# A change to a kernel

A Trainium2 kernel in Tile. Each change is traced through the code before it is run; then its result is given, and at the end why.

## The inputs

From the reference program:

~~~python
D_MODEL = 1024
BATCH = 1
SEQ = 512
DEPTH = 2
CTX_LEN = 256
GRID_W = 64
N_BRANCHES = 3
NA_HEADS = 8
NA_HEAD_DIM = 64
NA_WIDTH = NA_HEADS * NA_HEAD_DIM
NA_WIN_H = 8
NA_WIN_W = 16
GM_GROUPS = 4
GM_CHUNK = 128
GM_GROUP_DIM = 128
GM_WIDTH = GM_GROUPS * GM_GROUP_DIM
MLA_HEADS = 8
MLA_Q_RANK = 256
MLA_KV_RANK = 128
MLA_NOPE = 64
MLA_ROPE = 32
MLA_V = 64
MLA_QK = MLA_NOPE + MLA_ROPE
ROPE_AXIS_PAIRS = MLA_ROPE // 4
ROPE_THETA = 10000.0
FFN_HIDDEN = 4 * D_MODEL
Q_BLOCK = 128
NORM_EPS = 1e-6
NEG_INF = -1e30
MOD_SCALE = 0.5
OFF_NA_K = 0
OFF_NA_V = OFF_NA_K + NA_WIDTH
OFF_MLA_CKV = OFF_NA_V + NA_WIDTH
OFF_MLA_KR = OFF_MLA_CKV + MLA_KV_RANK
N_CTX_COLS = OFF_MLA_KR + MLA_ROPE
OFF_NA_Q = N_CTX_COLS
OFF_GM_U = OFF_NA_Q + NA_WIDTH
OFF_GM_V = OFF_GM_U + GM_WIDTH
OFF_MLA_CQ = OFF_GM_V + GM_WIDTH
OFF_GATES = OFF_MLA_CQ + MLA_Q_RANK
N_IN_COLS = OFF_GATES + N_BRANCHES * D_MODEL
DEPTH_2 = 1
MEM_LEN = 256
HEAD_DIM = 64
EPS = 1e-6
SB_HEADS = 8
MEM_HEADS = 4
def setup_inputs(seed=0):
    out = dict(first_inputs(seed))
    for name, value in second_inputs(seed + 1).items():
        if name != "x":
            out[name + "_2"] = value
    return out
def setup_inputs(seed=0):
    import zlib
    import numpy as np
    out = dict(_drawn_inputs(seed))
    spreads = {}
    factors = {'ctx': 3.119,
     'g_norm1': 7.886,
     'g_norm2': 4.118,
     'na_q_gain': 8.0,
     'na_k_gain': 8.0,
     'na_rpb': 8.0,
     'gm_ln_g': 8.0,
     'gm_ln_b': 8.0,
     'gm_b_s': 8.0,
     'mla_cq_gain': 8.0,
     'mla_ckv_gain': 8.0,
     'mla_q_gain': 8.0,
     'mla_k_gain': 8.0,
     'g_mix_2': 6.493,
     'g_mem_2': 8.0,
     'g_q_dil_2': 8.0,
     'g_k_dil_2': 8.0,
     'g_q_mem_2': 8.0,
     'g_k_mem_2': 8.0,
     'b_gate_2': 53.937,
     'g_ffn_2': 64.0}
    for name, (base, spread) in spreads.items():
        noise = np.random.default_rng([zlib.crc32(name.encode()), seed]).standard_normal(out[name].shape)
        drawn = base * np.exp(spread * noise) if base else spread * noise
        out[name] = jnp.asarray(drawn.astype(out[name].dtype))
    for name, factor in factors.items():
        out[name] = (out[name] * factor).astype(out[name].dtype)
    return out
~~~

## The kernel

This version passes the check below. Parts that the changes do not touch are left out, as marked.

~~~python
from contextlib import ExitStack
import numpy as np
import concourse.bass as bass
import concourse.tile as tile
from concourse import mybir
import concourse._compat as _compat
def _warn_once_fixed(msg, *args, **kwargs):
    pass
_compat.warn_once_per_call_stack = _warn_once_fixed
_compat.log.warn_once_per_call_stack = _warn_once_fixed
try:
    import concourse.bass as _b
    _b.log.warn_once_per_call_stack = _warn_once_fixed
except Exception:
    pass
FT = mybir.dt.float32
FR = mybir.dt.float32r
I32 = mybir.dt.int32
U32 = mybir.dt.uint32
AF = mybir.ActivationFunctionType
OP = mybir.AluOpType
AX = mybir.AxisListType
PSUM = bass.MemoryType.PSUM
P = 128
T = 512
C = 256
TC = T + C
D = 1024
EPS = 1e-6
FILL0 = (0, 0, 8)
FILL1 = (2, 2, 8)
# ... lines 32 to 37 stand in the diff
    a = w.reshape(kt, P, M // P, P).transpose(2, 1, 0, 3).reshape(M // P, P, K)
    if K < 1024:
        g = 1024 // K
        n = M // P
        a = a.reshape(n // g, g, P, K).transpose(0, 2, 1, 3).reshape(n // g, P, 1024)
    return a
def pack_tm(w, kk):
    K, W = w.shape
    n = K // (P * kk)
    a = w.reshape(n, kk, P, W).transpose(0, 2, 1, 3).reshape(n, P, kk * W)
    if kk * W < 1024:
        a = np.concatenate([a, np.zeros((n, P, 1024 - kk * W), a.dtype)], axis=2)
    return a
def cols_of(v):
    return np.ascontiguousarray(v.reshape(-1, P).T)
def MARK(nc, name):
    pass
class Vecs:
    def __init__(self):
        self.parts, self.off, self.n = [], {}, 0
    def add(self, name, a):
# ... lines 59 to 64 left out
        self.parts.append(a)
    def array(self):
        return np.ascontiguousarray(np.concatenate(self.parts, axis=1))
class Net:
    def __init__(self, tc, es, ap, voff):
        self.tc, self.nc, self.ap, self.voff = tc, tc.nc, ap, voff
        self.es = es
        self.cpool = es.enter_context(tc.tile_pool(name="cst", bufs=1))
        self.wpool = es.enter_context(tc.tile_pool(name="wts", bufs=2))
        self.spool = es.enter_context(tc.tile_pool(name="sml", bufs=2))
        self.pd = es.enter_context(tc.tile_pool(name="pd", bufs=2, space=PSUM))
        self.pb = es.enter_context(tc.tile_pool(name="pb", bufs=3, space=PSUM))
        self.pg = es.enter_context(tc.tile_pool(name="pg", bufs=1, space=PSUM))
        nc = self.nc
        v = ap["vec"]
        self.npool = es.enter_context(tc.tile_pool(name="nrm", bufs=1))
# ... lines 81 to 83 left out
        self.ident = self.v("ident")
# ... lines 85 to 88 left out
    def bank(self):
        return self.pb.tile([P, 512], FT, name="b")
# ... lines 91 to 103 left out
    def dbl(self):
        return self.pd.tile([P, 1024], FT, name="d")
# ... lines 106 to 111 left out
    def rsqrt(self, dst, ss, n, scale, rows=P):
        nc = self.nc
        a = self.spool.tile([P, 104], FT, name="rq_a")[:rows, :n]
        h = self.spool.tile([P, 104], FT, name="rq_h")[:rows, :n]
        t = self.spool.tile([P, 104], FT, name="rq_t")[:rows, :n]
        V = nc.vector
        V.tensor_scalar(a, ss, scale, EPS, op0=OP.mult, op1=OP.add)
        V.tensor_scalar(t.bitcast(I32), a.bitcast(I32), 1, None, op0=OP.arith_shift_right)
        V.tensor_scalar(dst.bitcast(I32), t.bitcast(I32), -1.0, float(0x5f3759df), op0=OP.mult, op1=OP.add)
        V.tensor_scalar(h, a, -0.5, None, op0=OP.mult)
        for _ in range(3):
            V.tensor_tensor(t, dst, dst, op=OP.mult)
            V.tensor_tensor(t, t, h, op=OP.mult)
            V.scalar_tensor_tensor(dst, t, 1.5, dst, op0=OP.add, op1=OP.mult)
class Stream:
    def __init__(self, net, src, ahead):
        self.n, self.src, self.total = net, src, src.shape[0]
        self.pos = self.done = 0
        self.ahead = ahead
        self.tiles = {}
        self.pool_lo = False
    def _emit(self):
        net, nc, u = self.n, self.n.nc, self.done
        if u % 2 == 0:
            g = min(2, self.total - u)
            self.stage = net.wpool.tile([P, 2, 1024], FT, name="wst")
# ... lines 138 to 141 left out
        hi = net.wpool.tile([P, 1024], FR, name="whi", bufs=3)
        lo = net.wpool.tile([P, 1024], FR, name="wlo", bufs=3)
        net.split(w, hi, lo, pool=self.pool_lo)
# ... lines 145 to 154 left out
def mm3(nc, out, whi, wlo, xhi, xlo, first, last, pin=lambda i: i):
    pin(nc.tensor.matmul(out, whi, xhi, start=first, stop=False))
    nc.tensor.matmul(out, whi, xlo, start=False, stop=False)
    nc.tensor.matmul(out, wlo, xhi, start=False, stop=last)
def gemm_fm(net, ws, m_n, kt, srcs, evac, bank=None, pin=lambda i: i):
    nc = net.nc
    bank = bank or net.any
# ... lines 162 to 192 left out
class SumSq:
    def __init__(self, net, n, pool=None):
        self.net, self.pool, self.n = net, pool or net.npool, n
        self.bufs = 2 if pool else 1
        self.acc = net.npool.tile([P, n], FT, name="sqa%d" % n)
    def add(self, k, src):
# ... lines 199 to 202 left out
        sq = self.pool.tile([P, 512], FT, name="sq", bufs=self.bufs)[:, :self.n]
        nc.scalar.activation(sq, src, AF.Square)
        nc.vector.tensor_tensor(self.acc, self.acc, sq, op=OP.add)
def norm_stat(net, pool, src, n, sq=None):
    nc = net.nc
    nt = n // P
    if sq is None:
        sq = SumSq(net, n)
        for k in range(8):
            sq.add(k, src(k))
    ss = net.bank()
    for j in range(nt):
        nc.tensor.matmul(ss[:, j:j + 1], sq.acc[:, j * P:(j + 1) * P], net.ones[:, 0:1], start=True, stop=True)
    rs = net.spool.tile([P, 4], FT, name="rs")
# ... lines 217 to 221 left out
    nc.tensor.matmul(bc, net.ones, dg, start=True, stop=True)
    return bc
def norm_apply(net, pool, src, n, A, B, hi, lo, bc, ks=range(8)):
# ... lines 225 to 239 left out
def norm_fm(net, pool, src, n, A, B, hi, lo, sq=None):
    norm_apply(net, pool, src, n, A, B, hi, lo, norm_stat(net, pool, src, n, sq))
class Mod:
    def __init__(self, net, ap, tiles, dst):
        self.net, self.ap, self.tiles, self.dst = net, ap, tiles, dst
        self.pos = 0
        self.pool = None
    def stop(self):
        self.pool = None
    def start(self, pool):
        net, nc = self.net, self.net.nc
        self.pool = pool
        self.sb = []
        for i, nm in enumerate(("c", "cc")):
# ... lines 254 to 256 left out
            self.sb.append(s)
    def step(self, n):
        net, nc = self.net, self.net.nc
        if self.pool is None:
            return
        for _ in range(n):
# ... lines 263 to 269 left out
                                                  ap=[[D, P], [P * D, 2], [1, D]]))
            for i in range(2 if both else 1):
                junk = self.pool.tile([P, D], FT, name="mj")
                nc.vector.tensor_tensor_reduce(out=junk, in0=self.w[:, self.pos % 2], in1=self.sb[i], scale=1.0,
                                               scalar=0.0, op0=OP.mult, op1=OP.add,
                                               accum_out=self.dst[i][l][:, j:j + 1])
            self.pos += 1
    def derive(self, l, which, i, out_a, g):
        net, nc = self.net, self.net.nc
        m = self.dst[i][l]
        b = net.v("bmod%d" % l)
        s = slice(which * 8, which * 8 + 8)
        nc.vector.tensor_tensor(m[:, s], m[:, s], b[:, s], op=OP.add)
        if out_a is not None:
# ... lines 284 to 294 stand in the diff
            nc.vector.tensor_tensor_reduce(out=p, in0=src, in1=bias, scale=1.0, scalar=-3e38, op0=OP.add, op1=OP.max,
                                           accum_out=mx)
            src = p
        else:
            nc.vector.tensor_reduce(mx, src, axis=AX.X, op=OP.max)
        nc.vector.tensor_scalar(mx, mx, -scale, None, op0=OP.mult)
        nc.scalar.activation(p, src, AF.Exp, bias=mx, scale=scale, accum_out=sm)
        return p, sm
    def norm(self, p, sm, i):
        net, nc = self.net, self.net.nc
        nc.vector.reciprocal(sm, sm)
        if i % 2:
            nc.scalar.activation(p, p, AF.Copy, scale=sm)
        else:
            nc.vector.tensor_scalar(p, p, sm, None, op0=OP.mult)
# ... lines 310 to 316 stand in the diff
            for j in range(a, e):
                nc.tensor.transpose(b[:, (j - a) * P:(j - a + 1) * P], p[:, j * P:(j + 1) * P], net.ident)
            dst = pT[:, a:e].rearrange("p a b -> p (a b)")
            if a == 0:
                nc.vector.tensor_copy(dst, b[:, :(e - a) * P])
            else:
                nc.scalar.copy(dst, b[:, :(e - a) * P])
        return pT
    def run(self, units):
        n = len(units)
        S = [dict() for _ in range(n)]
        for i in range(n + 3):
            if i < n:
                S[i]["p"], S[i]["sm"], S[i]["W"] = units[i]["score"]()
            if 0 <= i - 1 < n:
                self.norm(S[i - 1]["p"], S[i - 1]["sm"], i)
            if 0 <= i - 2 < n:
                S[i - 2]["pT"] = self.trans(S[i - 2]["p"], S[i - 2]["W"])
            j = i - 3
            if 0 <= j < n and j % 2 == 1:
                units[j]["pv"](S[j - 1]["pT"], S[j]["pT"])
def pv_pair(nc, o, v, pTs, half=64):
    n = len(v)
    for j in range(n):
        for s in range(2):
            nc.tensor.matmul(o[s * 64:s * 64 + 64], v[j][s], pTs[s][:, j], start=j == 0, stop=j == n - 1)
class Block1:
    def __init__(self, net, ws, l, h, nq, y, mod):
        self.net, self.ws, self.l, self.h, self.nq, self.y, self.mod = net, ws, l, h, nq, y, mod
        self.N = nq * P
        self.tc = net.tc
# ... lines 348 to 350 left out
    def srcs(self):
        return [(a[0], a[1], n) for a, n in zip(self.h, (T, C))][:2 if self.nq == 6 else 1]
    def y_out(self, pair, o, n, base):
        nc = self.net.nc
        self.net.split(o[:, :n], self.y[0][:, pair, base:base + n], self.y[1][:, pair, base:base + n])
    def ctx_units(self, pipe, pair, ostate, qk, vget, scale):
        net, nc = self.net, self.net.nc
        units = []
        for t in range(4, 6):
            for s in range(2):
                def score(t=t, s=s):
                    d = net.dbl()
                    qk(d[:, :C], pair * 2 + s, t)
                    p, sm = pipe.softmax(d[:, :C], C, None, scale)
                    return p, sm, C
                def pv(a, b, t=t):
                    if t == 4:
                        ostate["c"] = net.bank()
                    o = ostate["c"]
                    pv_pair(nc, o[:, (t - 4) * P:(t - 3) * P], [[vget(4 + j, pair * 2 + s) for s in range(2)] for j in range(2)],
                            (a, b))
                    if t == 5:
                        self.y_out(pair, o, C, T)
                units.append(dict(score=score, pv=pv))
        return units
    def na(self):
        net, nc, tc, l, ws, nq = self.net, self.net.nc, self.tc, self.l, self.ws, self.nq
        with ExitStack() as es:
            p1 = es.enter_context(tc.tile_pool(name="na1", bufs=1))
            vtm = p1.tile([P, 6, 512], FT, name="vtm")
            kT = p1.tile([P, 4, TC], FT, name="kT")
# ... lines 382 to 385 left out
            with tc.tile_pool(name="na2", bufs=1) as p2:
                raws = {}
                def evac_n(nm, n):
                    raw = p2.tile([P, n, 512], FT, name=nm)
                    ss = p2.tile([P, n * 8], FT, name=nm + "s")
                    rs = p2.tile([P, n * 8], FT, name=nm + "r")
                    raws[nm] = (raw, rs)
                    def f(t, o):
                        sq = p2.tile([P, 512], FT, name="sqh", bufs=2)
                        nc.scalar.copy(raw[:, t], o)
                        nc.scalar.activation(sq, o, AF.Square)
                        nc.vector.tensor_reduce(ss[:, t * 8:t * 8 + 8], sq.rearrange("p (h d) -> p h d", d=64),
                                                axis=AX.X, op=OP.add)
                        self.mod.step(1)
                        if t == n - 1:
                            net.rsqrt(rs, ss, n * 8, 1.0 / 64)
                            for i in range(n):
                                v = raw[:, i].rearrange("p (h d) -> p h d", d=64)
                                nc.vector.tensor_tensor(v, v, rs[:, i * 8:i * 8 + 8, None].to_broadcast([P, 8, 64]),
                                                        op=OP.mult)
# ... lines 406 to 415 left out
                for nm in ("kraw", "qraw"):
                    raw = raws[nm][0]
                    n = 6 if nm == "kraw" else nq
                    for pr in range(4):
                        for a, e in ((0, 4), (4, n)):
# ... lines 421 to 429 left out
                            else:
                                nc.vector.tensor_scalar(qP[:64, 2 * pr, a * P:e * P], b[:64, :w], gqk[:64], None,
                                                        op0=OP.mult)
                                nc.scalar.activation(qP[64:, 2 * pr + 1, a * P:e * P], b[64:, :w], AF.Copy,
                                                     scale=gqk[64:])
            p3 = es.enter_context(tc.tile_pool(name="na3", bufs=1))
# ... lines 436 to 440 left out
            pipe = Pipe(net, p3)
# ... lines 442 to 453 left out
            os = {}
# ... lines 455 to 457 left out
            for pr in range(4):
                for b in range(4):
                    lo, hi = max(0, b - 1), min(4, b + 2)
                    for s in range(2):
                        def score(pr=pr, b=b, s=s, i=i, lo=lo, hi=hi):
                            w = (hi - lo) * P
                            load(i + 2)
                            d = net.dbl()
                            q = qP[:, 2 * pr + s, b * P:(b + 1) * P]
                            nc.tensor.matmul(d[:, 512 - w:512], q, kT[:, pr, lo * P:hi * P], start=True, stop=True)
                            nc.tensor.matmul(d[:, 512:512 + C], q, kT[:, pr, T:], start=True, stop=True)
                            p, sm = pipe.softmax(d[:, 512 - w:512 + C], w + C, bias[i % 3][:, 384 - w:], 1.0)
                            return p, sm, w + C
                        def pv(a, c, pr=pr, b=b, lo=lo, hi=hi):
                            if b == 0:
                                os["x"] = net.bank()
                            ts = list(range(lo, hi)) + [4, 5]
                            pv_pair(nc, os["x"][:, b * P:(b + 1) * P],
                                    [[vtm[:, t, (2 * pr + s) * 64:(2 * pr + s + 1) * 64] for s in range(2)] for t in ts],
                                    (a, c))
                            if b == 3:
                                self.y_out(pr, os["x"], T, 0)
                        units.append(dict(score=score, pv=pv))
                        i += 1
                if nq == 6:
                    def qk(o, hd, t):
                        nc.tensor.matmul(o, qP[:, hd, t * P:(t + 1) * P], kT[:, hd // 2, T:], start=True, stop=True)
                    units += self.ctx_units(pipe, pr, os, qk, lambda t, hd: vtm[:, t, hd * 64:(hd + 1) * 64], 1.0)
            pipe.run(units)
    def mla(self):
        net, nc, tc, l, ws, nq = self.net, self.net.nc, self.tc, self.l, self.ws, self.nq
        sc = 96.0 ** -0.5
        with ExitStack() as es:
            p1 = es.enter_context(tc.tile_pool(name="ml1", bufs=1))
            cqT = p1.tile([P, 2, self.N], FT, name="cqT")
            ckT = p1.tile([P, TC], FT, name="ckT")
            krr = p1.tile([P, 6, 32], FT, name="krr")
            skr = p1.tile([P, 6], FT, name="skr")
# ... lines 496 to 502 left out
            G = nc.gpsimd
            for i in range(2):
                gb = grow[:, i, None, :].to_broadcast([P, 4, 32])
                G.tensor_tensor(tabs[:, 2 * i], C2, gb, op=OP.mult)
                for a in range(2):
                    for hf in range(2):
                        o0 = a * 16 + hf * 8
                        o1 = a * 16 + (1 - hf) * 8
                        G.tensor_tensor(tabs[:, 2 * i + 1, :, o0:o0 + 8], S2[:, :, o0:o0 + 8], gb[:, :, o1:o1 + 8],
                                        op=OP.mult)
            gcol = p1.tile([96, 2], FT, name="gcol")
            nc.vector.tensor_copy(gcol[:, 1:2], net.v("mlq%d" % l)[:96])
            nc.vector.memset(gcol[64:96, 0:1], 1.0)
            nc.vector.tensor_tensor(gcol[:64, 0:1], net.v("mlq%d" % l)[:64], net.v("mlk%d" % l)[:64], op=OP.mult)
            nc.vector.tensor_copy(gcol[:64, 1:2], gcol[:64, 0:1])
            def rope(out, src, t, i, nh):
                c = tabs[:, 2 * i, t, None, :].to_broadcast([P, nh, 32])
                s = tabs[:, 2 * i + 1, t, None, :].to_broadcast([P, nh, 32])
                tmp = p1.tile([P, 4, 32], FT, name="rtmp", bufs=2)[:, :nh]
                for a in range(2):
                    for hf in range(2):
                        o0 = a * 16 + hf * 8
                        o1 = a * 16 + (1 - hf) * 8
                        G.tensor_tensor(tmp[:, :, o0:o0 + 8], src[:, :, o1:o1 + 8], s[:, :, o0:o0 + 8], op=OP.mult)
                G.tensor_tensor(out, src, c, op=OP.mult)
                G.tensor_tensor(out, out, tmp, op=OP.add)
            with tc.tile_pool(name="ml2", bufs=1) as p2:
                cr = p2.tile([P, 6, 416], FT, name="cr")
                ss = p2.tile([P, 12], FT, name="css")
                rs = p2.tile([P, 12], FT, name="crs")
                nc.vector.memset(ss, 1.0)
                def evac(t, o):
# ... lines 535 to 537 left out
                    nc.scalar.activation(j[:, :P], o[:, :P], AF.Square, accum_out=ss[:, t:t + 1])
                    nc.scalar.activation(j[:, :32], o[:, P:160], AF.Square, accum_out=skr[:, t:t + 1])
                    if w == 416:
                        nc.scalar.activation(j, o[:, 160:416], AF.Square, accum_out=ss[:, 6 + t:7 + t])
                    if t < 4:
                        rope(krr[:, t:t + 1], cr[:, t:t + 1, P:160], t, 1, 1)
                    else:
                        G.tensor_tensor(krr[:, t], cr[:, t, P:160], grow[:, 1], op=OP.mult)
                gemm_tm(net, ws, 8, 2, 416, self.stat, [416] * nq + [256] * (6 - nq), evac)
                nc.vector.tensor_scalar(ss[:, 6:], ss[:, 6:], 0.5, None, op0=OP.mult)
                net.rsqrt(rs, ss, 12, 1.0 / P)
                for t in range(6):
                    nc.vector.tensor_scalar(cr[:, t, :P], cr[:, t, :P], rs[:, t:t + 1], None, op0=OP.mult)
                    if t < nq:
                        nc.vector.tensor_scalar(cr[:, t, 160:], cr[:, t, 160:], rs[:, 6 + t:7 + t], None, op0=OP.mult)
                for c0, dst, g, n in ((0, ckT, net.v("mlckv%d" % l), 6), (160, cqT[:, 0], net.v("mlcq%d" % l, 0, 1), nq),
                                      (288, cqT[:, 1], net.v("mlcq%d" % l, 1, 2), nq)):
                    for a, e in ((0, 4), (4, n)):
                        if e <= a:
                            continue
                        b = net.bank()
# ... lines 559 to 658 stand in the diff
            p1 = es.enter_context(tc.tile_pool(name="gm1", bufs=1))
            vg = p1.tile([P, 4, self.N], FT, name="vg")
            ug = p1.tile([P, 4, self.N], FT, name="ug")
            vn = p1.tile([P, nq, 512], FT, name="vn")
            wsT = p1.tile([P, 4, P], FT, name="wsT")
            nc.sync.dma_start(wsT, net.ap["gmws"][l])
            rows = p1.tile([P, 3, 512], FT, name="grows")
            gr = net.ap["gmrow"]
            nc.sync.dma_start(rows, bass.AP(tensor=gr.tensor, offset=gr.offset + l * 1536, ap=[[0, P], [512, 3], [1, 512]]))
            def nat(a):
                return a.rearrange("p (b r c) -> p b r c", b=4, r=8, c=16)
            def evac_to(dst):
                def f(m, ps):
                    o = dst[:, m, :T].rearrange("p (r b c) -> p b r c", b=4, r=8, c=16)
                    for b in range(4):
                        nc.scalar.activation(o[:, b], nat(ps[0])[:, b], AF.Gelu)
                    if nq == 6:
                        nc.scalar.activation(dst[:, m, T:], ps[1], AF.Gelu)
                    self.mod.step(1)
                return f
            gemm_fm(net, ws, 4, 8, self.srcs(), evac_to(vg))
            for t in range(nq):
                b = net.bank()
                for j in range(4):
                    nc.tensor.transpose(b[:, j * P:(j + 1) * P], vg[:, j, t * P:(t + 1) * P], net.ident)
                st = net.spool.tile([P, 6], FT, name="bst")
                mv = net.spool.tile([P, 2], FT, name="bmv")
                rs = net.spool.tile([P, 1], FT, name="brs")
                nc.vector.bn_stats(st, b)
                nc.vector.bn_aggr(mv, st)
                net.rsqrt(rs, mv[:, 1:2], 1, 1.0)
                nc.vector.tensor_scalar(vn[:, t], b, mv[:, 0:1], rs, op0=OP.subtract, op1=OP.mult)
# ... lines 691 to 693 left out
            for g in range(4):
                for a, e in ((0, 4), (4, nq)):
                    if e <= a:
                        continue
                    w = (e - a) * P
                    b = net.bank()
# ... lines 700 to 703 left out
                    nc.vector.tensor_tensor(y.rearrange("p (t q) -> p t q", q=P),
                                            b[:, :w].rearrange("p (t q) -> p t q", q=P),
                                            rows[:, 2, None, g * P:(g + 1) * P].to_broadcast([P, e - a, P]), op=OP.add)
# ... lines 707 to 713 left out
def ffn(net, ws, srcs, hb, x, gt, pl, after, mod, sqs):
    nc = net.nc
    nt = 32 // hb
    N = sum(s[2] for s in srcs)
    for bk in range(nt):
        hid = [pl.tile([P, hb, N], FR, name=nm, bufs=2) for nm in ("hdh", "hdl")]
# ... lines 720 to 731 left out
        for s in srcs:
            hs.append((hid[0][:, :, a:a + s[2]], hid[1][:, :, a:a + s[2]], s[2]))
            a += s[2]
        def ev2(m, ps):
            for i, o in enumerate(ps):
                xt = x[i][:, m]
                if after is not None and bk == nt - 1 and i == 0:
                    after(m, o, gt[i][:, m:m + 1], xt)
                else:
                    nc.vector.scalar_tensor_tensor(xt, o, gt[i][:, m:m + 1], xt, op0=OP.mult, op1=OP.add)
                    if bk == nt - 1:
                        sqs[i].add(m, xt)
        gemm_fm(net, ws, 8, hb, hs, ev2)
def gates(net, ws, srcs, bias, pl, gsig, fill, tick, ln=False):
    nc = net.nc
    cnt = [0]
    N = sum(q[2] for q in srcs)
    def bank():
# ... lines 750 to 756 stand in the diff
            nc.scalar.activation(d, o, AF.Exp if ln else AF.Tanh, scale=-1.0 if ln else 0.5, **b)
        if ln:
            nc.vector.tensor_scalar(s, s, 1.0, None, op0=OP.add)
            nc.vector.reciprocal(s, s)
        nc.sync.dma_start(gsig[:, m, :N], s)
        tick()
    gemm_fm(net, ws, 8, 8, srcs, ev, bank)
def prods(net, ws, br, gsig, ysrc, kt, N, dst, out, ln=False):
    nc, tc = net.nc, net.tc
    with tc.tile_pool(name="mg%d" % br, bufs=1) as pl:
        ld = {}
        def load(m):
            if m < 8:
                ld[m] = [pl.tile([P, N], FT, name="msig", bufs=4)]
                nc.sync.dma_start(ld[m][0], gsig[:, m, :N])
                if br:
                    ld[m].append(pl.tile([P, N], FT, name="mprev", bufs=4))
                    nc.sync.dma_start(ld[m][1], dst[:, m, :N])
        def prod(m, ps):
# ... lines 776 to 778 left out
            for i, o in enumerate(ps):
# ... lines 780 to 783 left out
            if br < 2:
                nc.sync.dma_start(dst[:, m, :N], s)
# ... lines 786 to 790 left out
class Block2:
    def __init__(self, net, ws, h, y):
        self.net, self.ws, self.h, self.y, self.tc = net, ws, h, y, net.tc
    def stick(self):
        net, nc, tc, ws, h = self.net, self.net.nc, self.tc, self.ws, self.h
        with ExitStack() as es:
            p1 = es.enter_context(tc.tile_pool(name="sb1", bufs=1))
            kP = p1.tile([P, 8, T], FT, name="skP")
            qT = p1.tile([P, 4, T], FT, name="sqT")
            vtm = p1.tile([P, 4, 512], FT, name="svt")
            nc.gpsimd.memset(kP, 0.0)
            srcs = [(h[0], h[1], T)]
            def evq(m, ps):
                nc.scalar.activation(qT[:, m], ps[0], AF.Copy, scale=0.125)
# ... lines 805 to 815 left out
            p2 = es.enter_context(tc.tile_pool(name="sb2", bufs=1))
            units = [(pr, kt) for pr in range(4) for kt in range(3, -1, -1)]
            n = len(units)
            S = [dict() for _ in units]
            acc = {}
            os = {}
# ... lines 822 to 824 left out
            def s1(i):
# ... lines 826 to 833 left out
                sp = v2(p2.tile([P, 1024], FT, name="ssp", bufs=2), w)
# ... lines 835 to 842 left out
            def s2(i):
                pr, kt = units[i]
                w = S[i]["w"]
                sp = S[i]["sp"]
# ... lines 847 to 863 left out
            def s3(i):
# ... lines 865 to 868 left out
                for s in range(2):
                    hd = 2 * pr + s
# ... lines 871 to 873 left out
                for s in range(2 if kt < 3 else 0):
                    hd = 2 * pr + s
# ... lines 876 to 886 left out
    def dil(self):
        net, nc, tc, ws, h = self.net, self.net.nc, self.tc, self.ws, self.h
        with ExitStack() as es:
            p1 = es.enter_context(tc.tile_pool(name="dl1", bufs=1))
            qP = p1.tile([P, 12, T], FT, name="dqP")
            kT = p1.tile([P, 6, T], FT, name="dkT")
            vtm = p1.tile([P, 4, 768], FT, name="dvt")
# ... lines 894 to 896 left out
            with tc.tile_pool(name="dl2", bufs=1) as p2:
                stat = lambda t, k: (h[0][:, k, t::4], h[1][:, k, t::4])
                raws = []
                ss = p2.tile([P, 2, 4, 12], FT, name="dss")
                rs = p2.tile([P, 2, 4, 12], FT, name="drs")
                for i in range(2):
                    raw = p2.tile([P, 4, 768], FT, name="draw%d" % i)
                    raws.append(raw)
                    for hf in range(2):
                        def ev(t, o, raw=raw, hf=hf, i=i):
                            sq = p2.tile([P, 384], FT, name="dsq", bufs=2)
                            nc.vector.tensor_copy(raw[:, t, hf * 384:hf * 384 + 384], o)
                            nc.scalar.activation(sq, o, AF.Square)
                            nc.vector.tensor_reduce(ss[:, i, t, hf * 6:hf * 6 + 6], sq.rearrange("p (h d) -> p h d", d=64),
                                                    axis=AX.X, op=OP.add)
# ... lines 912 to 930 left out
            p3 = es.enter_context(tc.tile_pool(name="dl3", bufs=1))
            pipe = Pipe(net, p3)
# ... lines 933 to 944 left out
            os = {}
            i = 0
            for jp in range(2):
                for r in range(4):
                    for s in range(2):
                        def score(j=2 * jp + s, r=r, i=i):
                            load(i + 3)
                            d = net.dbl()
                            rr = slice(r * P, (r + 1) * P)
                            nc.tensor.matmul(d[:, :512], qP[:, j, rr], kT[:, j // 2], start=True, stop=True)
                            nc.tensor.matmul(d[:, 512:640], qP[:, 4 + j, rr], kT[:, 2 + j // 2, rr], start=True, stop=True)
                            nc.tensor.matmul(d[:, 640:768], qP[:, 8 + j, rr], kT[:, 4 + j // 2, rr], start=True, stop=True)
                            p, sm = pipe.softmax(d[:, :768], 768, bias.pop(i), 1.0)
                            return p, sm, 768
                        def pv(a, c, jp=jp, r=r):
                            if r == 0:
                                os["x"] = net.bank()
                            o = os["x"]
                            vs = []
                            for blk, t in enumerate([0, 1, 2, 3, r, r]):
                                g = max(0, blk - 3)
                                vs.append([vtm[:, t, (4 * g + 2 * jp + s) * 64:(4 * g + 2 * jp + s + 1) * 64] for s in range(2)])
                            pv_pair(nc, o[:, r * P:(r + 1) * P], vs, (a, c))
                            if r == 3:
                                ov = o.rearrange("p (r i) -> p r i", r=4)
                                net.split(ov, self.y[0][:, jp].rearrange("p (i r) -> p r i", r=4),
                                          self.y[1][:, jp].rearrange("p (i r) -> p r i", r=4))
# ... lines 972 to 974 left out
    def mem(self):
        net, nc, tc, ws, h = self.net, self.net.nc, self.tc, self.ws, self.h
        with ExitStack() as es:
            p1 = es.enter_context(tc.tile_pool(name="me1", bufs=1))
# ... lines 979 to 983 left out
            with tc.tile_pool(name="me2", bufs=1) as p2:
# ... lines 985 to 987 left out
                with tc.tile_pool(name="me3", bufs=1) as p3:
# ... lines 989 to 994 left out
                    def f(t, o):
                        nc.vector.tensor_copy(raw[:, t], o)
                        j = p2.tile([P, P], FT, name="ej", bufs=2)
                        for hd in range(4):
                            c = base + 4 * t + hd
                            nc.scalar.activation(j, o[:, hd * P:(hd + 1) * P], AF.Square, accum_out=ss[:, c:c + 1])
# ... lines 1001 to 1028 left out
                    def score(hd=hd, t=t):
                        d = net.dbl()
                        nc.tensor.matmul(d[:, :C], qT[:, hd, t * P:(t + 1) * P], kT[:, hd], start=True, stop=True)
                        p, sm = pipe.softmax(d[:, :C], C, None, sc)
                        return p, sm, C
                    def pv(a, c, hd=hd, t=t):
                        if t == 1:
                            os["x"] = net.bank()
                        o = os["x"]
                        for i, pt in enumerate((a, c)):
                            tt = t - 1 + i
                            for j in range(2):
                                nc.tensor.matmul(o[:, tt * P:(tt + 1) * P], vtm[:, j, hd * P:(hd + 1) * P], pt[:, j],
                                                 start=j == 0, stop=j == 1)
                        if t == 3:
                            net.split(o, self.y[0][:, hd], self.y[1][:, hd])
# ... lines 1045 to 1065 left out
def decode(net, p2, sv, ixf, t0, nt, outs, side=lambda: None):
    nc = net.nc
    V = nc.vector
# ... lines 1069 to 1071 left out
    def tile(name, w=16, dt=FT, bufs=1):
        return p2.tile([P, 24, w], dt, name=name, bufs=bufs)[:, :n]
# ... lines 1074 to 1094 left out
    V.tensor_tensor(gt, gt, gs.to_broadcast([P, n, 16]), op=OP.mult)
# ... lines 1096 to 1121 left out
    for src, dst in zip(res, outs if t0 or SP < P else ()):
# ... lines 1123 to 1128 left out
def peer_route(net, ws, h, gdram, early, sparse):
    nc, tc = net.nc, net.tc
    V, G = nc.vector, nc.gpsimd
    with ExitStack() as es:
        p1 = es.enter_context(tc.tile_pool(name="pr1", bufs=1))
# ... lines 1134 to 1142 left out
        with tc.tile_pool(name="pr2", bufs=1) as p2:
# ... lines 1144 to 1182 left out
        p3 = es.enter_context(tc.tile_pool(name="pr3", bufs=1))
# ... lines 1184 to 1207 left out
class Sparse:
    def __init__(self, net, h, pl):
        self.net, self.pl, self.pos, self.queue = net, pl, 0, []
# ... lines 1211 to 1224 left out
    def pairs(self, i1, i2, gt):
        V = self.net.nc.vector
# ... lines 1227 to 1229 left out
        for _ in range(n):
# ... lines 1231 to 1236 left out
        net, j = self.net, i % P
# ... lines 1238 to 1256 left out
        net, nc = self.net, self.net.nc
# ... lines 1258 to 1266 left out
    def __init__(self, net, wp, h, adram, pl):
        self.net, self.wp, self.h, self.adram, self.pl = net, wp, h, adram, pl
        self.m, self.lim = 0, NS * NB - TAIL
    def step(self, n, pin=lambda i: i):
        net, nc, h = self.net, self.net.nc, self.h
# ... lines 1272 to 1283 left out
def peer_mix(net, ws, h, x, gdram, adram, early, sparse, out):
    nc, tc = net.nc, net.tc
    nb = P // NB
    with tc.tile_pool(name="pm", bufs=1) as pl:
# ... lines 1288 to 1337 left out
def program(tc, ap, voff, out, upto=99):
    nc = tc.nc
    with ExitStack() as es:
        pass
        net = Net(tc, es, ap, voff)
# ... lines 1343 to 1345 left out
        hcp = hcs.enter_context(tc.tile_pool(name="hcp", bufs=1))
# ... lines 1347 to 1362 left out
        def normx(l, w, xs, h, pl, sqs=(None, None), bcs=None):
# ... lines 1364 to 1375 left out
        with tc.tile_pool(name="pro", bufs=1) as pl:
# ... lines 1377 to 1412 left out
        for l in range(L):
# ... lines 1414 to 1416 left out
            with ExitStack() as ls:
# ... lines 1418 to 1423 left out
                sgp = ls.enter_context(tc.tile_pool(name="sgp", bufs=1)) if l else None
# ... lines 1425 to 1433 left out
                with ExitStack() as ms:
                    if l == 0:
                        mod.start(ms.enter_context(tc.tile_pool(name="modp", bufs=1)))
# ... lines 1437 to 1445 left out
                sgp = sgp or ls.enter_context(tc.tile_pool(name="sgp", bufs=1))
# ... lines 1447 to 1525 left out
        with tc.tile_pool(name="n1p", bufs=1) as pl:
# ... lines 1527 to 1566 left out
        with tc.tile_pool(name="n1p", bufs=1) as pl:
# ... lines 1568 to 1605 left out
    units = []
# ... lines 1607 to 1622 left out
    wuq, wukv, gmws = [], [], []
    for l in range(L):
        W = f["w_in"][l]
        units += [pack_tm(W[:, 0:512], 2), pack_tm(W[:, 512:1024], 2), pack_tm(W[:, 1184:1696], 2)]
        G = W[:, 2976:]
# ... lines 1628 to 1659 left out
    W = f["w_in_2"][0]
    G = f["w_gate_2"][0]
# ... lines 1662 to 1727 left out
    ar, voff, _ = prepare(inputs)
# ... lines 1729 to 1739 left out
~~~

## The check

Each version is built for the chip and then run in the instruction-level simulator with its race detector on. The run must end, and the outputs must be finite and agree with the reference within bounds. A version can fail by a data race, a semaphore race, a deadlock, NaN or inf, wrong values, a read of memory that it has not written, or a refusal by the build. The simulator fills memory that was never written with NaN and refuses most reads of bytes that still belong to an earlier tile. Tile gives a tile its slot at its first write; tiles of one tag take their slots in the order in which the code first writes them, while other ready work may be reordered; a deadlock over slots is found when the kernel is built.

## Change 1, to the kernel above

~~~diff
--- before.py
+++ after.py
@@ -32,6 +32,7 @@
 FILL2 = (4, 2, 5)
 NEG = -1e30
 L = 2
+MSTEP = 4
 def pack_fm(w):
     K, M = w.shape
     kt = K // P
@@ -284,11 +285,11 @@
             nc.vector.scalar_tensor_tensor(out_a, m[:, s], 1.0, g, op0=OP.add, op1=OP.mult)
         return m[:, s]
 class Pipe:
-    def __init__(self, net, pool):
-        self.net, self.pool = net, pool
+    def __init__(self, net, pool, sp=4, pt=4):
+        self.net, self.pool, self.sp, self.pt = net, pool, sp, pt
     def softmax(self, src, W, bias, scale):
         net, nc = self.net, self.net.nc
-        p = self.pool.tile([P, 768], FT, name="sp", bufs=4)[:, :W]
+        p = self.pool.tile([P, 768], FT, name="sp", bufs=self.sp)[:, :W]
         mx = net.spool.tile([P, 1], FT, name="mx", bufs=4)
         sm = net.spool.tile([P, 1], FT, name="sm", bufs=4)
         if bias is not None:
@@ -310,7 +311,7 @@
     def trans(self, p, W):
         net, nc = self.net, self.net.nc
         nb = W // P
-        pT = self.pool.tile([P, 6, P], FT, name="pT", bufs=4)
+        pT = self.pool.tile([P, 6, P], FT, name="pT", bufs=self.pt)
         for a in range(0, nb, 4):
             e = min(nb, a + 4)
             b = net.bank()
@@ -559,100 +560,114 @@
                         for t in range(a, e):
                             nc.tensor.transpose(b[:, (t - a) * P:(t - a + 1) * P], cr[:, t, c0:c0 + P], net.ident)
                         nc.scalar.activation(dst[:, a * P:e * P], b[:, :(e - a) * P], AF.Copy, scale=g)
-            for hf in range(2):
-                MARK(nc, "mla-proj")
-                with ExitStack() as e2:
-                    p3 = e2.enter_context(tc.tile_pool(name="ml3", bufs=1))
-                    qT = p3.tile([P, 4, self.N], FT, name="qT")
-                    kT = p3.tile([P, 4, TC], FT, name="mkT")
-                    vtm = p3.tile([P, 6, 4, 64], FT, name="mv")
-                    with tc.tile_pool(name="ml4", bufs=1) as p4:
-                        kraw = p4.tile([P, 6, 4, 96], FT, name="kraw2")
-                        qraw = p4.tile([P, nq, 4, 96], FT, name="qraw2")
-                        ss = p4.tile([P, 48], FT, name="hss")
-                        rs = p4.tile([P, 48], FT, name="hrs")
-                        nr = 24 + 4 * nq
-                        wq = p4.tile([P, 2, 384], FT, name="wq")
-                        nc.sync.dma_start(wq, net.ap["wuq"][l, :, :, hf * 384:hf * 384 + 384])
-                        wk = p4.tile([P, 512], FT, name="wk")
-                        nc.sync.dma_start(wk, net.ap["wukv"][l, :, hf * 512:hf * 512 + 512])
-                        for t in range(6):
-                            o = net.bank()
-                            nc.tensor.matmul(o, ckT[:, t * P:(t + 1) * P], wk, start=True,
-                                             stop=True)
-                            ov = o.rearrange("p (h c) -> p h c", c=P)
-                            nc.vector.tensor_copy(kraw[:, t, :, :64], ov[:, :, :64])
-                            nc.scalar.copy(vtm[:, t], ov[:, :, 64:])
-                            sq = p4.tile([P, 4, 96], FT, name="hsq", bufs=2)
-                            nc.scalar.activation(sq[:, :, :64], ov[:, :, :64], AF.Square)
-                            nc.vector.tensor_reduce(ss[:, 4 * t:4 * t + 4], sq[:, :, :64], axis=AX.X, op=OP.add)
-                            nc.vector.tensor_scalar(ss[:, 4 * t:4 * t + 4], ss[:, 4 * t:4 * t + 4], skr[:, t:t + 1], None,
-                                                    op0=OP.add)
-                        for t in range(nq):
-                            o = net.bank()[:, :384]
-                            for k in range(2):
-                                nc.tensor.matmul(o, cqT[:, k, t * P:(t + 1) * P], wq[:, k],
-                                                 start=k == 0, stop=k == 1)
-                            sq = p4.tile([P, 4, 96], FT, name="hsq", bufs=2)
-                            nc.scalar.copy(qraw[:, t].rearrange("p h c -> p (h c)"), o)
-                            nc.scalar.activation(sq.rearrange("p h c -> p (h c)"), o, AF.Square)
-                            nc.vector.tensor_reduce(ss[:, 24 + 4 * t:28 + 4 * t], sq, axis=AX.X, op=OP.add)
-                        net.rsqrt(rs[:, :nr], ss[:, :nr], nr, 1.0 / 96)
-                        for t in range(6):
-                            r = rs[:, 4 * t:4 * t + 4, None]
-                            nc.vector.tensor_tensor(kraw[:, t, :, :64], kraw[:, t, :, :64], r.to_broadcast([P, 4, 64]),
-                                                    op=OP.mult)
-                            G.tensor_tensor(kraw[:, t, :, 64:], krr[:, t, None, :].to_broadcast([P, 4, 32]),
-                                            r.to_broadcast([P, 4, 32]), op=OP.mult)
-                            if t < nq:
-                                nc.vector.tensor_tensor(qraw[:, t], qraw[:, t],
-                                                        rs[:, 24 + 4 * t:28 + 4 * t, None].to_broadcast([P, 4, 96]),
-                                                        op=OP.mult)
-                                if t < 4:
-                                    rope(qraw[:, t, :, 64:], qraw[:, t, :, 64:], t, 0, 4)
-                        for hd in range(4):
-                            for raw, dst, n in ((kraw, kT, 6), (qraw, qT, nq)):
-                                for a, e in ((0, 4), (4, n)):
-                                    if e <= a:
-                                        continue
-                                    b = net.bank()
-                                    for t in range(a, e):
-                                        nc.tensor.transpose(b[:96, (t - a) * P:(t - a + 1) * P], raw[:, t, hd], net.ident)
-                                    w = (e - a) * P
-                                    if raw is kraw:
-                                        nc.vector.tensor_copy(dst[:96, hd, a * P:e * P], b[:96, :w])
-                                    else:
-                                        nc.scalar.activation(dst[:96, hd, a * P:e * P], b[:96, :w], AF.Copy,
-                                                             scale=gcol[:, a // 4:a // 4 + 1])
-                    MARK(nc, "mla-att")
-                    pipe = Pipe(net, e2.enter_context(tc.tile_pool(name="ml5", bufs=1)))
-                    units = []
-                    os = {}
-                    for pr in range(2):
-                        for t in range(4):
-                            for s in range(2):
-                                def score(pr=pr, t=t, s=s):
-                                    hd = 2 * pr + s
-                                    d = net.dbl()
-                                    q = qT[:96, hd, t * P:(t + 1) * P]
-                                    nc.tensor.matmul(d[:, :512], q, kT[:96, hd, :T], start=True, stop=True)
-                                    nc.tensor.matmul(d[:, 512:TC], q, kT[:96, hd, T:], start=True, stop=True)
-                                    p, sm = pipe.softmax(d[:, :TC], TC, None, sc)
-                                    return p, sm, TC
-                                def pv(a, c, pr=pr, t=t):
-                                    if t == 0:
-                                        os["x"] = net.bank()
-                                    pv_pair(nc, os["x"][:, t * P:(t + 1) * P],
-                                            [[vtm[:, j, 2 * pr + s] for s in range(2)] for j in range(6)], (a, c))
-                                    if t == 3:
-                                        self.y_out(2 * hf + pr, os["x"], T, 0)
-                                units.append(dict(score=score, pv=pv))
-                        if nq == 6:
-                            def qk(o, hd, t):
-                                hd = hd % 4
-                                nc.tensor.matmul(o, qT[:96, hd, t * P:(t + 1) * P], kT[:96, hd, T:], start=True, stop=True)
-                            units += self.ctx_units(pipe, 2 * hf + pr, os, qk, lambda t, hd: vtm[:, t, hd % 4], sc)
-                    pipe.run(units)
+            p3 = es.enter_context(tc.tile_pool(name="ml3", bufs=1))
+            nr = 12 + 2 * nq
+            def proj(pp, S):
+                qT = S["q"] = p3.tile([P, 2, self.N], FT, name="qT", bufs=2)
+                kT = S["k"] = p3.tile([P, 2, TC], FT, name="mkT", bufs=2)
+                vtm = S["v"] = p3.tile([P, 6, 2, 64], FT, name="mv", bufs=2)
+                kraw = p3.tile([P, 6, 2, 96], FT, name="kraw2")
+                qraw = p3.tile([P, nq, 2, 96], FT, name="qraw2")
+                ss = p3.tile([P, 24], FT, name="hss")
+                rs = p3.tile([P, 24], FT, name="hrs")
+                wq = p3.tile([P, 2, 192], FT, name="wq")
+                nc.sync.dma_start(wq, net.ap["wuq"][l, :, :, pp * 192:pp * 192 + 192])
+                wk = p3.tile([P, 256], FT, name="wk")
+                nc.sync.dma_start(wk, net.ap["wukv"][l, :, pp * 256:pp * 256 + 256])
+                for t in range(6):
+                    o = net.bank()[:, :256]
+                    nc.tensor.matmul(o, ckT[:, t * P:(t + 1) * P], wk, start=True, stop=True)
+                    ov = o.rearrange("p (h c) -> p h c", c=P)
+                    nc.vector.tensor_copy(kraw[:, t, :, :64], ov[:, :, :64])
+                    nc.scalar.copy(vtm[:, t], ov[:, :, 64:])
+                    sq = p3.tile([P, 2, 96], FT, name="hsq", bufs=2)
+                    nc.scalar.activation(sq[:, :, :64], ov[:, :, :64], AF.Square)
+                    r = ss[:, 2 * t:2 * t + 2]
+                    nc.vector.tensor_reduce(r, sq[:, :, :64], axis=AX.X, op=OP.add)
+                    nc.vector.tensor_scalar(r, r, skr[:, t:t + 1], None, op0=OP.add)
+                    yield
+                for t in range(nq):
+                    o = net.bank()[:, :192]
+                    for k in range(2):
+                        nc.tensor.matmul(o, cqT[:, k, t * P:(t + 1) * P], wq[:, k], start=k == 0, stop=k == 1)
+                    sq = p3.tile([P, 2, 96], FT, name="hsq", bufs=2)
+                    nc.scalar.copy(qraw[:, t].rearrange("p h c -> p (h c)"), o)
+                    nc.scalar.activation(sq.rearrange("p h c -> p (h c)"), o, AF.Square)
+                    nc.vector.tensor_reduce(ss[:, 12 + 2 * t:14 + 2 * t], sq, axis=AX.X, op=OP.add)
+                    yield
+                net.rsqrt(rs[:, :nr], ss[:, :nr], nr, 1.0 / 96)
+                for t in range(6):
+                    r = rs[:, 2 * t:2 * t + 2, None]
+                    nc.vector.tensor_tensor(kraw[:, t, :, :64], kraw[:, t, :, :64], r.to_broadcast([P, 2, 64]), op=OP.mult)
+                    G.tensor_tensor(kraw[:, t, :, 64:], krr[:, t, None, :].to_broadcast([P, 2, 32]),
+                                    r.to_broadcast([P, 2, 32]), op=OP.mult)
+                    if t < nq:
+                        nc.vector.tensor_tensor(qraw[:, t], qraw[:, t],
+                                                rs[:, 12 + 2 * t:14 + 2 * t, None].to_broadcast([P, 2, 96]), op=OP.mult)
+                        if t < 4:
+                            rope(qraw[:, t, :, 64:], qraw[:, t, :, 64:], t, 0, 2)
+                    yield
+                for hd in range(2):
+                    for raw, dst, n in ((kraw, kT, 6), (qraw, qT, nq)):
+                        for a, e in ((0, 4), (4, n)):
+                            if e <= a:
+                                continue
+                            b = net.bank()
+                            for t in range(a, e):
+                                nc.tensor.transpose(b[:96, (t - a) * P:(t - a + 1) * P], raw[:, t, hd], net.ident)
+                            w = (e - a) * P
+                            if raw is kraw:
+                                nc.vector.tensor_copy(dst[:96, hd, a * P:e * P], b[:96, :w])
+                            else:
+                                nc.scalar.activation(dst[:96, hd, a * P:e * P], b[:96, :w], AF.Copy,
+                                                     scale=gcol[:, a // 4:a // 4 + 1])
+                            yield
+            MARK(nc, "mla-proj")
+            S = [dict() for _ in range(4)]
+            for _ in proj(0, S[0]):
+                pass
+            MARK(nc, "mla-att")
+            pipe = Pipe(net, p3, 4, 3 if nq == 6 else 4)
+            units, os, steps = [], {}, {}
+            def hook(pr, f):
+                def g():
+                    r = f()
+                    if pr < 3:
+                        if pr not in steps:
+                            steps[pr] = proj(pr + 1, S[pr + 1])
+                        for _ in range(MSTEP):
+                            next(steps[pr], None)
+                    return r
+                return g
+            for pr in range(4):
+                us = []
+                for t in range(4):
+                    for s in range(2):
+                        def score(pr=pr, t=t, s=s):
+                            d = net.dbl()
+                            q, k = S[pr]["q"][:96, s, t * P:(t + 1) * P], S[pr]["k"][:96, s]
+                            nc.tensor.matmul(d[:, :512], q, k[:, :T], start=True, stop=True)
+                            nc.tensor.matmul(d[:, 512:TC], q, k[:, T:], start=True, stop=True)
+                            p, sm = pipe.softmax(d[:, :TC], TC, None, sc)
+                            return p, sm, TC
+                        def pv(a, c, pr=pr, t=t):
+                            if t == 0:
+                                os["x"] = net.bank()
+                            pv_pair(nc, os["x"][:, t * P:(t + 1) * P],
+                                    [[S[pr]["v"][:, j, s] for s in range(2)] for j in range(6)], (a, c))
+                            if t == 3:
+                                self.y_out(pr, os["x"], T, 0)
+                        us.append(dict(score=score, pv=pv))
+                if nq == 6:
+                    def qk(o, hd, t):
+                        R = S[hd // 2]
+                        nc.tensor.matmul(o, R["q"][:96, hd % 2, t * P:(t + 1) * P], R["k"][:96, hd % 2, T:], start=True,
+                                         stop=True)
+                    us += self.ctx_units(pipe, pr, os, qk, lambda t, hd: S[hd // 2]["v"][:, t, hd % 2], sc)
+                for u in us:
+                    u["score"] = hook(pr, u["score"])
+                units += us
+            pipe.run(units)
     def gm(self):
         net, nc, tc, l, ws, nq = self.net, self.net.nc, self.tc, self.l, self.ws, self.nq
         with ExitStack() as es:
@@ -750,7 +765,7 @@
         cnt[0] += 1
         return net.own() if cnt[0] <= fill or cnt[0] % 2 else net.bank()
     def ev(m, ps):
-        s = pl.tile([P, N], FT, name="sig", bufs=2)
+        s = pl.tile([P, N], FT, name="sig", bufs=1 if N > T else 2)
         for i, o in enumerate(ps):
             d = s[:, i * T:i * T + o.shape[1]]
             b = {} if bias is None else dict(bias=bias[:, m:m + 1])
~~~

### Trace

1. Hunks, in order.
- `MSTEP = 4`: a new constant, generator steps per score call.
- `Pipe.__init__`: `sp`, `pt` arguments, default 4.
- `softmax`: tag `sp` takes `bufs=self.sp`.
- `trans`: tag `pT` takes `bufs=self.pt`.
- `mla`: two halves of four heads become four pairs. `proj` is a generator interleaved with the scores of the previous pair. Pools ml3, ml4, ml5 merge into ml3. `qT`, `mkT`, `mv` get 2 slots; `kraw2`, `qraw2`, `hss`, `hrs`, `wq`, `wk` keep 1. `pT` gets 3 slots when nq == 6. PSUM tag `b` (3 slots) is now shared by `proj`, `trans` and `os`.
- `gates`: tag `sig` drops to 1 slot when N > T.

2. Does each generator finish before its pair is scored? Yields for nq = 6: 6 + 6 + 6, plus 2 heads × (2 + 2) = 8, total 26. Units per pair: 8 + 4 = 12, so 48 `next` calls. For nq = 4: 6 + 4 + 6 + 2 × (2 + 1) = 22 yields against 8 × 4 = 32 calls. Both finish in the 7th and 6th unit respectively. `steps[pr]` is created once, and `pr < 3` stops at `proj(3, ...)`. `S[pr+1]` is complete before its first score.

3. Indices. `wq` takes `pp * 192`, two heads of 96, ending at 768; `wk` takes `pp * 256`, ending at 1024. Old `hf` with local heads 2·pr+s equals global pair 2·hf+pr, so the order matches. `ss`: k sums at 0..11, q sums at `12 + 2 * t`, ending at 24 for nq = 6 and 20 for nq = 4; `nr` is 24 or 20, so `rsqrt` reads only written columns. `ctx_units` passes `pair * 2 + s`, and `hd // 2`, `hd % 2` recover pair and head. `qk` closes over no loop variable. `y_out(pr, ...)` covers 0..3. Matmul outputs of 256 and 192 columns fit a bank; GpSimd operands are all SBUF.

4. `pT` with 3 slots (nq = 6). In `run`, trip i writes pT[i-2], then, for odd j = i-3, `pv` reads pT[j-1] and pT[j].
- i=2: pT0. i=3: pT1. i=4: pT2, then pv(1) reads pT0, pT1. Three live.
- i=5: pT3 needs a slot; pT0 was last read by pv(1), earlier in code. i=6: pT4 takes pT1's slot, then pv(3) reads pT2, pT3.
- i=7: pT5 takes pT2's slot, freed by pv(3).
The peak is pT[j-1], pT[j], pT[j+1], exactly three, and every reuse waits on a reader that comes earlier in the code. No cycle on this tag.

5. Tag `b`, 3 slots. `os["x"]` is first written at pv(t=0), j=1, trip 4, and released by `y_out` at pv(t=3), j=7, trip 10. `ostate["c"]` is written at j=9, trip 12, released at j=11, trip 14. The next pair's `os["x"]` starts at j=13, trip 16. For nq = 4 the next starts at j=9, after j=7. At most one long-lived bank exists, leaving two. Does `proj` hold a bank across a `yield`? In the k loop the copy, `scalar.copy` and Square of `o` all precede the `yield`; the q loop and the transpose loop are alike. `trans` banks are copied out within `trans`. Each bank write therefore waits only on earlier code. First-write order equals code order, so the held bank does not block a later one permanently.

6. `qT`, `mkT`, `mv` with 2 slots. `proj(pr+1)` starts after the first score of pair pr and needs the slot of pair pr-1. Scores of pair pr-1, the last readers of its q and k, all come earlier in the code, and the first writes of new q and k are at yield 19 onward. Closed for `qT` and `mkT`.

7. `mv` is tighter. Take nq = 6, `proj(2)` at trip 12: `nc.scalar.copy(vtm[:, t], ov[:, :, 64:])` for t=0..3 is coded at trip 12, while S[0]["v"] is still read by pv(9) at trip 12 and pv(11) at trip 14, both later in code. S[1]["v"] is live. So the write of S[2]["v"] must wait for pv(11). Can pv(11) be reached? It needs pT10 and pT11, made by `trans` at trips 12 and 13, each through `net.bank()`.
- Trip 12, code order of `b` first writes: o(t=0), o(t=1), o(t=2), o(t=3), then the `trans` bank for unit 10, then `ostate["c"]` at pv(9).
- o(t=0) is released only after its `scalar.copy` into the new `vtm`, which has no slot. The same holds for o(1) and o(2), since they write the same tile.
- Three slots are held by o(0), o(1), o(2). o(3) has no slot, and tiles of one tag are first written in code order, so the `trans` bank for unit 10 comes after o(3).
- pT10 is never produced, pv(11) never runs, S[0]["v"] is never released, the new `vtm` never gets a slot.
Even o(3) alone suffices: it is first written before the `trans` bank, and `ostate["c"]`, needed by pv(9) and pv(11), is ordered after it too. The cycle is closed: mv slot → pv(11) → bank for unit 10 → o(3) → release of o(0) → mv slot.

8. The same count for nq = 4: `proj(2)` starts at trip 8, pv(5) is at trip 8 and pv(7) at trip 10, with `os["x"]` holding one bank until pv(7). o(0) and o(1) fill the other two; `trans` for unit 6 at trip 8 follows o(3) in code order and is stuck. The cycle appears for either layer. At trip 0, `proj(1)` finds the second `mv` slot free, so the first blocked point is `proj(2)`.

9. Single-slot tags. `wq`, `wk`, `kraw2`, `qraw2`, `hss`, `hrs` of proj(pr+1) wait on readers in proj(pr), finished earlier in code. `sig` with one slot: each `ev` writes it after the previous `dma_start(gsig[:, m, :N], s)` has read it, which only serializes. `sp` stays at 4.

10. Space, ml3 for nq = 6, per partition: `qT` 2×6144, `mkT` 2×6144, `mv` 2×3072, raws 2×4608, `wq` 1536, `wk` 1024, `hsq` 1536, `sp` 12288, `pT` 9216: about 65.5 KB. Old peak: 12288 + 12288 + 6144 plus ml5 24576, about 55 KB. The rest of SBUF use is in lines left out, so the total cannot be formed.

11. Weighing. Indices, generator counts and `pT` close. The `mv`/`b` cycle of steps 7 and 8 follows from printed lines and the first-write order of a tag, on every schedule. A space refusal from 10 KB of growth is possible but unshown. The forecast is a deadlock over slots, found when the kernel is built.

Verdict before the run: it deadlocks (chance of passing: 12 in 100).

### Result

The version deadlocked.

~~~text
DeadlockException: Deadlock detected!
Tile wk_6155 (needed by I-6156, InstDMACopy from kernel.py::576) is waiting for a slot of tag 'wk' (without tag= or offset=, a tile's tag is its name) of pool 'ml3' (bufs=1); all of that tag's slots are held by wk_5654.
Tile wq_6153 (needed by I-6154, InstDMACopy from kernel.py::574) is waiting for a slot of tag 'wq' (without tag= or offset=, a tile's tag is its name) of pool 'ml3' (bufs=1); all of that tag's slots are held by wq_5652.
Tile b_5680 (needed by I-5681, InstMatmult from kernel.py::579) is waiting for a slot of tag 'b' (without tag= or offset=, a tile's tag is its name) of pool 'pb' (bufs=3); all of that tag's slots are held by b_5656, b_5664, b_5672.
Tile mv_5647 (needed by I-5659, InstTensorCopy from kernel.py::582) is waiting for a slot of tag 'mv' (without tag= or offset=, a tile's tag is its name) of pool 'ml3' (bufs=2); all of that tag's slots are held by mv_4957, mv_5169.
Tile sp_5749 (needed by I-5754, InstActivation from kernel.py::302) is waiting for a slot of tag 'sp' (without tag= or offset=, a tile's tag is its name) of pool 'ml3' (bufs=4); all of that tag's slots are held by sp_5594, sp_5623, sp_5639, sp_5703.
Tile d_5880 (needed by I-5881, InstMatmult from kernel.py::649) is waiting for a slot of tag 'd' (without tag= or offset=, a tile's tag is its name) of pool 'pd' (bufs=2); all of that tag's slots are held by d_5746, d_5802.
Tile wst_7453 (needed by I-7454, InstDMACopy from kernel.py::140) is waiting for a slot of tag 'wst' (without tag= or offset=, a tile's tag is its name) of pool 'wts' (bufs=2); all of that tag's slots are held by wst_7202, wst_7320.
Tile whi_7262 (needed by I-7264, InstTensorCopy from kernel.py::109) is waiting for a slot of tag 'whi' (without tag= or offset=, a tile's tag is its name) of pool 'wts' (bufs=3); all of that tag's slots are held by whi_7086, whi_7144, whi_7204.
[cut]
~~~

## Trying a fix

Step 7 found it: mv_5647 is the `vtm` of `proj(2)`, its two slots held by mv_4957 and mv_5169; b_5656, b_5664, b_5672 are o(0) to o(2), and b_5680 is o(3). Starting `proj` after the previous pair's last `pv` costs no SBUF, unlike a third `mv` slot.

~~~diff
--- before.py
+++ after.py
@@ -33,5 +33,5 @@
 NEG = -1e30
 L = 2
-MSTEP = 4
+MSTEP = 5
 def pack_fm(w):
     K, M = w.shape
@@ -665,5 +665,5 @@
                                          stop=True)
                     us += self.ctx_units(pipe, pr, os, qk, lambda t, hd: S[hd // 2]["v"][:, t, hd % 2], sc)
-                for u in us:
+                for u in us[3:]:
                     u["score"] = hook(pr, u["score"])
                 units += us
~~~

Pair pr-1 ends its `pv` calls on trip 2 of pair pr; the first `proj` step now comes on trip 3, so every `mv` reader is coded before the reuse. For nq = 4, five hooked units times 5 give 25 calls against 22 yields; for nq = 6, 45 against 26. No tile grows. The remaining risk is a space refusal or a second fault that the deadlock hid in the left-out lines. Chance of passing: 85 in 100.

The patched version passed the check.

The run confirms that the slot cycle is gone and that the space still fits; the patched version was not run on a chip. The patch cures the fault. It gives up the overlap of `proj` with the first three scores of pairs 0 to 2, though `proj(1)` had a free `mv` slot. A third `mv` slot, 3072 bytes more, is another place; it was not run.

## Why change 1 failed

Tile first writes the tiles of one tag in the order of the code, so banks whose release waits for a slot of another tag hold back the later banks that are needed to free that slot. That rule comes from the check's description. In the original kernel each half's `pipe.run(units)` ended in the code before the next `mv` was written, so no waiting copy stood ahead of a reader.

On a chip. The build stops while the instructions are being ordered, so no program exists and nothing reaches a chip.

The trace in hindsight. The forecast was right, and step 7 decided it. Step 5's "Each bank write therefore waits only on earlier code" is false: the k-loop banks of `proj(2)` are released only after a `pv` coded two trips later, and the next bank write waits on that release. Step 5's closing claim that the held bank "does not block a later one permanently" falls with it: at nq = 4 the bank of `os["x"]` is one of the three that block the next. Step 6's "yield 19 onward" holds for nq = 6; for nq = 4 it is 17. Step 10's old peak "about 55 KB" omits ml4 (27,008 bytes, above ml5's 24,576): it is about 57.7 KB, so the growth is about 8 KB, not 10. Its total rested on left-out lines; the patched version allocates the same tiles and passed, which settles space, `pT` with 3 slots and `sig` with 1. Step 8's nq = 4 cycle was not run alone.

To carry over. When a producer is interleaved into a software pipeline with a double-buffered tag, compare the trip of its first write with the trip of the last lagging read of the tile two generations back. If the write comes first in code, check whether it holds slots of a shared tag that the reader needs.
